# A change to a kernel

A Trainium2 kernel in raw Bass. Each change is traced through the code before it is run; then its result is given, and at the end why.

## The inputs

From the reference program:

~~~python
D_MODEL = 1024
BATCH = 1
SEQ = 512
DEPTH = 2
MLA_HEADS = 4
QK_NOPE_DIM = 128
QK_ROPE_DIM = 64
QK_HEAD_DIM = QK_NOPE_DIM + QK_ROPE_DIM
V_HEAD_DIM = 128
Q_LORA_RANK = 256
KV_LORA_RANK = 128
ROPE_THETA = 10000.0
SB_HEADS = 4
SB_HEAD_DIM = 128
D_FF = 2816
CONV_WIDTH = 3
BLOCK_Q = 128
SUB = 16
N_SUB = BLOCK_Q // SUB
EPS = 1e-6
N_MOD = 6
MLA_WIDTH = MLA_HEADS * V_HEAD_DIM
SB_WIDTH = SB_HEADS * SB_HEAD_DIM
IN_SPLITS = (Q_LORA_RANK, KV_LORA_RANK, QK_ROPE_DIM, SB_WIDTH, SB_WIDTH, SB_WIDTH, D_MODEL, D_MODEL)
D_IN = sum(IN_SPLITS)
IN_SPLIT_POINTS = [sum(IN_SPLITS[:i + 1]) for i in range(len(IN_SPLITS) - 1)]
CTX_LEN = 256
GRID_W = 64
N_MIXERS = 2
N_HEADS = 16
N_KV_HEADS = 4
HEAD_DIM = D_MODEL // N_HEADS
KV_GROUP = N_HEADS // N_KV_HEADS
ROPE_PAIRS_PER_AXIS = HEAD_DIM // 4
Q_BLOCK = 128
CONV_WIDTH_2 = 31
CONV_PAD = CONV_WIDTH_2 // 2
D_FF_2 = (((8 * D_MODEL + 2) // 3 + 255) // 256) * 256
N_CONV_LAYERS = (DEPTH + N_MIXERS - 1) // N_MIXERS
def setup_inputs(seed=0):
    out = dict(first_inputs(seed))
    for name, value in second_inputs(seed + 1).items():
        if name != "x":
            out[name + "_2"] = value
    return out
def setup_inputs(seed=0):
    import zlib
    import numpy as np
    out = dict(_drawn_inputs(seed))
    spreads = {}
    factors = {'g_norm1': 8.0,
     'b_in': 6.863,
     'g_q_lat': 8.0,
     'g_kv_lat': 8.0,
     'g_q_head': 8.0,
     'g_k_head': 8.0,
     'g_norm2': 6.708,
     'b_conv': 6.88,
     'conv_b_pw1_2': 64.0,
     'conv_b_dw_2': 200.0,
     'conv_ln_g_2': 23.632,
     'conv_ln_b_2': 64.0,
     'conv_b_pw2_2': 64.0,
     'attn_q_g_2': 64.0,
     'attn_k_g_2': 64.0,
     'ctx_2': 4.085,
     'c_ctx_2': 4.177,
     'b_mod_2': 8.0,
     'norm_g_2': 6.834,
     'conv_w_pw1_2': 2.775,
     'conv_w_dw_2': 2.767,
     'attn_wq_2': 2.731,
     'attn_wk_2': 2.722}
    for name, (base, spread) in spreads.items():
        noise = np.random.default_rng([zlib.crc32(name.encode()), seed]).standard_normal(out[name].shape)
        drawn = base * np.exp(spread * noise) if base else spread * noise
        out[name] = __import__('jax').numpy.asarray(drawn.astype(out[name].dtype))
    for name, factor in factors.items():
        out[name] = (out[name] * factor).astype(out[name].dtype)
    return out
~~~

## The kernel

This version passes the check below. Parts that the changes do not touch are left out, as marked.

~~~python
import math
import numpy as np
import concourse.bass as bass
from concourse import mybir
ALU = mybir.AluOpType
ACT = mybir.ActivationFunctionType
AX = mybir.AxisListType
F32 = mybir.dt.float32
F32R = mybir.dt.float32r
I32 = mybir.dt.int32
P = 128
EPS = 1e-6
# ... lines 13 to 15 left out
class Tally:
    def __init__(self, known):
        self.known = known
        self.at = {}
# ... lines 20 to 22 left out
        self.squares, self.square_free = [], {}
        self.h_reader, self.h_before = [None], {}
        self.tmp_slot = {}
    def mark(self, name, *event, by=1):
        self.raised[name] = self.raised.get(name, 0) + by
        assert (name, event) not in self.at, (name, event)
        self.at[name, event] = self.raised[name]
        return self.sems[name], by
    def ready(self, name, *event):
        if self.known is None:
            return self.sems[name], self.at.get((name, event), 1)
        return self.sems[name], self.known[name, event]
def constants(theta, rope_half, seq, grid_w, pairs):
    i = np.arange(P)
    cols, at = [], {}
    def put(name, a):
        at[name] = (sum(c.shape[1] for c in cols), a.shape[1])
# ... lines 40 to 60 left out
def write(nc, a, out, tally):
    mark, ready = tally.mark, tally.ready
    _, SEQ, D = a["x"].shape
    CTX = a["ctx_2"].shape[1]
    DEPTH = a["w_in"].shape[0]
    KD = D // P
# ... lines 67 to 73 left out
    KVH, HD = 4, 64
# ... lines 75 to 79 left out
    C_QL, C_KV, C_KR, C_Q, C_K, C_V, C_GM, C_GS, _ = CUTS
# ... lines 81 to 89 left out
    RAW, WS, TM = 3, 3, 3
# ... lines 91 to 94 left out
    SV, SY, ST, SR = (sb(n, [SEQ]) for n in ("stat_v", "stat_y", "stat_t", "stat_r"))
    SQ = [sb(f"sq{i}", [SEQ]) for i in range(2)]
# ... lines 97 to 100 left out
    k_ctx = sb("k_ctx", [KVH, CTX])
    v_ctx = sb("v_ctx", [CTX // P, KVH * HD])
    BOTH = SEQ + CTX
# ... lines 104 to 113 left out
    def vector(name, src, n, dup=False):
# ... lines 115 to 142 left out
    VEC = sum(r[1] for r in vec_rows)
    VT = -(-VEC // P)
    vcols = sb("vcols", [VEC])
    def vec(name, i=0, n=1):
        c = vec_at[name] + i
        return vcols[:, c:c + n]
    def const(name, lo=0, n=None):
# ... lines 150 to 156 left out
    def at(name, kb, shape, dt=F32):
# ... lines 158 to 164 left out
    STATS = {"x": (SV, SY, ST, SR), "c": tuple(at(f"ctx_stat{i}", 52 + i, [CTX]) for i in range(4))}
# ... lines 166 to 213 left out
    k_hi, k_lo = at("k_hi", 32, [KVH, SEQ + CTX], F32R), at("k_lo", 44, [KVH, SEQ + CTX], F32R)
    v_hi, v_lo = at("v_hi", 56, [KT, KVH + 2, HD], F32R), at("v_lo", 65, [KT, KVH + 2, HD], F32R)
# ... lines 216 to 224 left out
    Y2 = at("Y2", 32, [KD, SEQ])
# ... lines 226 to 232 left out
    for row, n, src, dup in vec_rows:
# ... lines 234 to 250 left out
    def full(job):
        return ready("bank_full%d" % bank_of[job], *job)
    def free(job):
        return tally.sems["bank_free%d" % bank_of[job]], use_of[job]
# ... lines 255 to 258 left out
    def bank(job, n=SEQ):
        if n > SEQ:
            return banks2(job, n)
        return PS[:, bank_of[job], 0:n]
    def banks2(job, n):
        b = bank_of[job]
        return PS[:, b:b + 2, :].rearrange("p b n -> p (b n)")[:, 0:n]
# ... lines 266 to 274 stand in the diff
            return "x"
        return tag[1][-1] if tag[0] == "post" else "c" if tag[-1] == "c" else "x"
    def h_of(tag):
# ... lines 278 to 280 left out
    def head_in(job):
        return heads_in[attention_jobs.index(job) % len(heads_in)]
    def head_in_free(job):
        return full(("turned", *job)) if job[0] == "v2" else ready("low_parts", job)
    WARM = 8
# ... lines 286 to 292 left out
    SUMMED = ([("n2", l) for l in range(DEPTH)] + [("n1", 1), ("n", 0, "x"), ("post", ("att", "x")), ("post", ("ffn", 1, "x"))]
              + [("post", (*y, x)) for y in (("conv",), ("ffn", 0)) for x in "xc"])
    @block.tensor
    def _(pe):
        def begin(job, ring="work"):
# ... lines 298 to 313 left out
        def slab(key, src, k, w, kind="split"):
# ... lines 315 to 318 left out
            w *= 2 if kind == "twice" else 1
# ... lines 320 to 327 left out
        def gemm(job, w, xh, xl, n, cols=slice(0, P), start=True, stop=True):
# ... lines 329 to 340 left out
        def both(job, w, i, cols, x, c, first, last, streams="xc"):
# ... lines 342 to 346 left out
        def linear_both(job, src, c_tag, kind="split"):
            begin(job, "pair")
            w, hc = slab(job, k_p(src), KD, src.shape[1], kind), h_of(c_tag)
            tally.h_reader[0] = job
            for i in range(KD):
                mm = both(job, w, i, slice(0, P), (Hh[:, i, :], Hl[:, i, :]), (hc[0][:, i, :], hc[1][:, i, :]),
                          i == 0, i == KD - 1)
            mm.then_inc(*fill(job))
            release[job] = full(job)
        def linear_pair_both(tag, *two):
            c_tag = (*tag[:-1], "c")
            hc = h_of(c_tag)
            tally.h_before[tag] = tally.h_before[c_tag] = tally.h_reader[0]
            ws = []
            for job, src, kind in two:
                begin(job, "pair")
                ws.append(slab(job, k_p(src), KD, src.shape[1], kind))
            tally.h_reader[0] = two[1][0]
            for s, t in (("x", tag), ("c", c_tag)):
                for i in range(KD):
                    pe.wait_ge(*ready("h_low", t, i))
                    for (job, _, _), w in zip(two, ws):
                        mm = both(job, w, i, slice(0, P), (Hh[:, i, :], Hl[:, i, :]), (hc[0][:, i, :], hc[1][:, i, :]),
                                  i == 0, i == KD - 1, s)
                        if s == "c" and i == KD - 1:
                            mm.then_inc(*fill(job))
                            release[job] = full(job)
# ... lines 374 to 390 left out
        def stat(job, parts, n, matrix="ones"):
            for ev, lo, hi, first, final in parts:
                if first:
                    begin(job, "stat" if stream(job) == "x" else "mod")
                pe.wait_ge(*ready("squares", ev))
                i = len(tally.squares) % 2
                tally.squares.append(ev)
                mm = pe.matmul(bank(job, n), const(matrix)[lo:hi, :], SQ[i][lo:hi, 0:n], start=first, stop=final,
# ... lines 399 to 405 left out
        def summed_stat(tag, c, n):
            job, ev = ("ss", tag), (tag, c)
            if c > 0:
                i = len(tally.squares) % 2
                tally.squares.append(ev)
                tally.square_free[ev] = lambda: ready("sums", ev)
            if c == KD - 1:
                begin(job, "stat" if stream(job) == "x" else "mod")
                pe.wait_ge(*ready("sums", (tag, c - 1)))
                pe.matmul(bank(job, n), const("ones"), STATS[stream(job)][0][:, 0:n], start=True, stop=False,
                          skip_group_check=True)
                pe.wait_ge(*ready("squares", ev))
                pe.matmul(bank(job, n), const("ones"), SQ[i][:, 0:n], start=False, stop=True, skip_group_check=True)\
                  .then_inc(*fill(job))
                tally.square_free[ev] = lambda: full(job)
        def norm_stat(tag, c, n):
            if tag in SUMMED:
# ... lines 423 to 434 stand in the diff
            if holder.get(b):
                pe.wait_ge(*free(holder[b]))
            holder[b] = None
            for _ in range(count):
                pe.matmul(PS[:, b, :], const("ident"), cst[:, 0:512], start=True, stop=True)
        queue, pace = [], [0, 1]
        def start_mods(b, l, every):
            blocks = range(1 if (b, l) == (1, 0) else 0, MOD_BLOCKS)
            for k in blocks:
                for r in range(KD):
                    queue.append(("rows", (b, l, k), r))
# ... lines 446 to 464 left out
        def mods():
            pace[0] += 1
            if queue and pace[0] % pace[1] == 0:
                what, block_of, r = queue.pop(0)
                if what == "rows":
# ... lines 470 to 477 left out
                elif what == "turn":
# ... lines 479 to 528 left out
        def down(name, w_src, half, n, stat_tag):
            for j in range(KD):
                job = (*name, half, j)
                begin(job)
                for p, (lo, hi) in enumerate(PARTS):
                    key = (*job, p)
                    w = slab(key, k_p(w_src[(half * FH + lo) * P:(half * FH + hi) * P, j * P:(j + 1) * P]), hi - lo, P)
                    if j == 0:
                        pe.wait_ge(*ready("g_low", *name, half * FH + hi - 1))
# ... lines 538 to 549 left out
        def conv_both():
            for j in range(KD):
                w = {x: a["conv_w_pw1_2"][0, :, c0 + j * P:c0 + (j + 1) * P] for x, c0 in (("a", 0), ("g", D))}
                if j == 0:
                    linear_pair_both(("n", 0, "x"), *((("pw1" + x, "x", j), w[x], "split") for x in "ag"))
                else:
                    for x in "ag":
                        linear_both(("pw1" + x, "x", j), w[x], ("n", 0, "c"))
                    quad_taps(j - 1)
            for c in range(KD):
                if c == KD - 1:
                    quad_taps(c)
                for s, ring in (("x", "stat"), ("c", "mod")):
# ... lines 563 to 565 left out
                    at_s = slice(0, SEQ) if s == "x" else slice(C_AT, SPAN)
# ... lines 567 to 570 left out
            for s in ("x", "c"):
                pre(("ln", s), NS[s])
            pw2 = lambda j: a["conv_w_pw2_2"][0, :, j * P:(j + 1) * P]
            linear_pair_both(("ln", "x"), *((("pw2", "x", j), pw2(j), "split") for j in range(2)))
            for j in range(1, KD):
                if j > 1:
                    linear_both(("pw2", "x", j), pw2(j), ("ln", "c"))
                norm_stats(("post", ("conv", "x")), j - 1)
            norm_stats(("post", ("conv", "x")), KD - 1)
        def quad_taps(j):
# ... lines 581 to 585 left out
            for at_s, o in ((slice(0, SEQ), PS[:, b, :]), (slice(C_AT, SPAN), PS[:, b + 1, PAD:PAD + CTX])):
# ... lines 587 to 591 left out
                                       skip_group_check=True)
            mm.then_inc(*fill(job))
        def pre(tag, n):
            for c in range(KD):
# ... lines 596 to 611 stand in the diff
                one, two = i - 1, i - 2
                if one < len(jobs):
                    if jobs[one][0] == "v2":
                        values_turned(jobs[one], SEQ)
# ... lines 616 to 622 stand in the diff
                    job = ("swap2", name, g)
                    begin(job)
                    pe.wait_ge(*ready("head_scaled", *jobs[two]))
                    pe.matmul(bank(job), const("swap_pair"), head_in(jobs[two])[:, :],
                              start=True, stop=True).then_inc(*fill(job))
        def ctx_key_stat(g):
            stat(("ss", "k2", "c", g), [(("k2", "c", g), 0, P, True, True)], CTX, "blocks")
        def values_turned(job, n):
            begin(("turned", *job))
            pe.wait_ge(*free(("v2", "x", job[-1]) if job[0] == "v2" else job))
            for t in range(n // P):
                c = slice(t * P, (t + 1) * P)
# ... lines 635 to 637 left out
        def latents(l):
            w_in, tag = a["w_in"][l], ("n1", l)
            linear_pair(tag, SEQ, (("kv", l), w_in[:, C_KV:C_KR], "split"), (("kr", l), w_in[:, C_KR:C_Q], "twice"))
# ... lines 641 to 644 left out
            stat(("ss", "kv", l), [(("kv", l), 0, P, True, True)], SEQ)
            stat(("ss", "ql", l), [(("ql", l, j), 0, P, j == 0, j == QL - 1) for j in range(QL)], SEQ)
            for j in range(HEADS):
                linear(("q", l, j), ("q", l, j), w_in[:, C_Q + j * P:C_Q + (j + 1) * P], SEQ)
        def up_latents(l):
# ... lines 650 to 652 left out
            for h in range(HEADS):
                job = ("kn", l, h)
                begin(job)
                c = slice(2 * h * P, (2 * h + 1) * P)
                three(bank(job), w[0][:, 0, c], w[1][:, 0, c], kv_h[:, :], kv_l[:, :], True, True).then_inc(*fill(job))
            wv = [x[:, 0, :].rearrange("p (h two c) -> p h two c", h=HEADS, two=2)[:, :, 1, :] for x in w]
            for t in range(QT):
                job, tile = ("vm", l, t), slice(t * P, (t + 1) * P)
# ... lines 661 to 668 left out
            for pair in range(2):
# ... lines 670 to 676 left out
                for h in range(2):
                    job = ("qn", l, 2 * pair + h)
                    begin(job)
                    gemm(job, w, ql_h, ql_l, SEQ, slice(h * P, (h + 1) * P)).then_inc(*fill(job))
                job = ("qr", l, pair)
                begin(job)
                gemm(job, w, ql_h, ql_l, SEQ, slice(2 * P, 3 * P)).then_inc(*fill(job))
# ... lines 684 to 787 left out
        def merge(l):
            w_in, tag = a["w_in"][l], ("n1", l)
            for p in range(KD // 2):
# ... lines 791 to 793 left out
                for b, w_src, yh, yl in (("bm", "w_branch_mla", yml_h, yml_l), ("bs", "w_branch_sb", ysb_h, ysb_l)):
# ... lines 795 to 798 left out
                    for i in range(2):
                        job = (b, l, 2 * p + i)
                        begin(job)
                        gemm(job, w, yh, yl, SEQ, slice(i * P, (i + 1) * P)).then_inc(*fill(job))
# ... lines 803 to 883 left out
        def vec_columns(tiles, event):
            pe.wait_ge(*ready(event))
            for v0 in range(tiles[0], tiles[-1] + 1, 4):
                job = ("vec", v0)
                begin(job)
                for v in range(v0, min(v0 + 4, tiles[-1] + 1)):
                    rows = min(P, VEC - v * P)
# ... lines 891 to 944 left out
        for t in range(QT):
            for half in range(2):
                job = ("out_t", t, half)
                begin(job)
                if t == 0 and half == 0:
                    pe.wait_ge(*ready("x_new", ("ffn", 1, "x"), KD - 1))
# ... lines 951 to 968 left out
    def _(dve):
# ... lines 970 to 977 left out
        def after(inst, name, *event):
            inst.then_inc(*mark(name, *event))
            return tally.sems[name], tally.at[name, event]
        def own(inst):
            chain_n[0] += 1
            return after(inst, "dve_chain", chain_n[0])
        def ahead(key):
            for k, i in slabs_ahead(key, done):
# ... lines 986 to 989 left out
                _, low = halves(slab_of[k], raw[number[k] % RAW], Wl[i])
                dve.wait_ge(*ready("w_high", k))
                dve.tensor_tensor(low, src, high.bitcast(F32), ALU.subtract).then_inc(*mark("w_low", k))
# ... lines 993 to 1016 left out
        def tmp(event, ring="one"):
# ... lines 1018 to 1042 left out
        def sum_squares(tag, c):
            if 0 < c < KD - 1:
                s, ev = stream(("ss", tag)), (tag, c)
                v, n = STATS[s][0], NS[s]
                dve.wait_ge(*ready("squares", ev))
# ... lines 1048 to 1051 left out
        def scaled(o, x, g, n, rows=slice(0, P), s="x"):
            return dve.scalar_tensor_tensor(o, x, g, STATS[s][3][rows, 0:n], ALU.mult, ALU.mult)
        def norm_to_h(tag, n, g, sh, gains=None, ring="one"):
# ... lines 1055 to 1060 left out
            def low(c):
# ... lines 1062 to 1095 left out
        def post_norm(tag, n, src, gg, ring="one"):
# ... lines 1097 to 1117 left out
        def conv_both():
            dve.wait_ge(*full(("dn", 1, DEPTH - 1, "x", 1, KD - 1)))
# ... lines 1120 to 1188 left out
        def ffn_both():
            norms_to_h("f", 0)
            for lo, hi in F_GROUPS:
                for f in range(lo, hi):
# ... lines 1193 to 1198 left out
                    dve.tensor_tensor(o[:, 0:BOTH], SL[f % 2][:, :], bank(u3, BOTH), ALU.mult).then_inc(*empty(u3))
                    dve.wait_ge(*ready("g_high", "both", f))
                    low_of(gb_l[:, f % 4, :], gb_h[:, f % 4, :], i, BOTH, "g_low", "both", f)
                for j in range(KD):
# ... lines 1203 to 1205 left out
                    if lo > 0:
                        dve.wait_ge(*full(job))
                        dve.wait_ge(*free(("dn_both", 0, j)))
                        dve.tensor_tensor(YB[:, j, :], YB[:, j, :], bank(job, BOTH), ALU.add).then_inc(*empty(job))
# ... lines 1210 to 1212 left out
            post_norms(("ffn", 0), 0, 9)
        def ffn_2(l, s):
# ... lines 1215 to 1217 left out
            for half in range(2):
# ... lines 1219 to 1228 left out
                for j in range(KD):
# ... lines 1230 to 1232 left out
                    if half == 1:
# ... lines 1234 to 1236 left out
                        sum_squares(("post", ("ffn", l, s)), j - 1)
            post_norm(("ffn", l, s), n, Y, lambda c: col(2, l, s, 9, c))
# ... lines 1239 to 1244 left out
        def rope(job, buf, n):
# ... lines 1246 to 1248 left out
            t = own(dve.tensor_tensor(buf, buf, turnC[:, 0:n], ALU.mult))
# ... lines 1250 to 1253 left out
        def attention_inputs():
            norms_to_h("n", 1, "one")
            dve.wait_ge(*ready("turn_in"))
            jobs = attention_jobs
            for i in range(len(jobs) + 3):
                if i < len(jobs):
                    ahead(jobs[i])
                if 1 <= i <= len(jobs):
                    if jobs[i - 1][0] == "v2":
                        values_low(jobs[i - 1], SEQ)
# ... lines 1264 to 1270 stand in the diff
                    rope(("swap2", name, g), head_in(jobs[i - 2])[:, :], SEQ)
                if i >= 3 and jobs[i - 3][0] != "v2":
                    low_parts(jobs[i - 3])
        def values_low(job, n):
            c = job[-1]
            dve.wait_ge(*ready("v_high", c))
            o, first = slice(3 * c, 3 * c + 2), slice(3 * c, 3 * c + 1)
            t = after(dve.tensor_tensor(v_lo[:, 0:QT, o, :], bank(("turned", *job), n).rearrange("p (t g d) -> p t g d", t=QT, g=2),
                                        v_hi[:, 0:QT, o, :].bitcast(F32), ALU.subtract), "v_low", c)
            dve.wait_ge(*t)
            for v in (v_hi, v_lo):
                i = dve.tensor_copy(v[:, 0:QT, 3 * c + 2:3 * c + 3, :], v[:, 0:QT, first, :].bitcast(F32))
            i.then_inc(*empty(("turned", *job)))
        def low_parts(job):
            name, _, g = job
# ... lines 1286 to 1292 stand in the diff
                    i = dve.tensor_tensor(q_parts[at_l, 2 * g + e, :], src[at_h, :],
                                          q_parts[at_h, 2 * g + e, :].bitcast(F32), ALU.subtract)
            i.then_inc(*mark("low_parts", job))
        def head_norm(job, n):
            name, s, g = job
            x = head_in(job)[:, :] if s == "x" else k_ctx[:, g, :]
            rstd(("ss", *job), n, HD)
            sr["x"] = after(scaled(x, x, vec("q_g" if name == "q2" else "k_g"), n), "head_scaled", *job)
        def vec_columns(tiles):
            for v0 in range(tiles[0], tiles[-1] + 1, 4):
                job = ("vec", v0)
                lo, hi = v0 * P, min(v0 + 4, tiles[-1] + 1) * P
                hi = min(hi, VEC)
                dve.wait_ge(*full(job))
                dve.tensor_copy(vcols[:, lo:hi], bank(job, hi - lo)).then_inc(*empty(job))
                dve.wait_ge(*free(job))
        def half_angles():
            dve.wait_ge(*ready("sines"))
            t = own(dve.tensor_tensor(turnC[:, :], turnC[:, :], turnC[:, :], ALU.mult))
            dve.wait_ge(*t)
            own(dve.tensor_scalar(turnC[:, :], turnC[:, :], -2.0, 1.0, ALU.mult, ALU.add))
            t = own(dve.tensor_scalar(turnS[:, :], turnS[:, :], const("sign_half"), None, ALU.mult))
            dve.wait_ge(*t)
        own(dve.memset(PS[:, 7, :], 0.0))
# ... lines 1317 to 1319 left out
        t = own(dve.tensor_copy(angle[:, :], pos_i[:, :]))
        dve.wait_ge(*t)
        t = own(dve.tensor_scalar(angle[:, :], angle[:, :], const("inv_freq"), None, ALU.mult))
        dve.wait_ge(*t)
        t = own(dve.tensor_scalar(turns[:, :], angle[:, :], 1.0 / (2 * math.pi), None, ALU.mult))
        for op in (ALU.add, ALU.subtract):
            dve.wait_ge(*t)
            t = own(dve.tensor_scalar(turns[:, :], turns[:, :], MAGIC, None, op))
# ... lines 1328 to 1330 left out
        for c in (c1, c2, c3):
            dve.wait_ge(*t)
            t = own(dve.scalar_tensor_tensor(angle[:, :], turns[:, :], -c, angle[:, :], ALU.mult, ALU.add))
# ... lines 1334 to 1336 left out
        def first_gains():
# ... lines 1338 to 1340 left out
            dve.wait_ge(*gain(DER[1, 0][:, 0:KD, 0], MOD[1, 0][:, KD:2 * KD, 0], vec(("g1", 0), 0, KD), True))
        for l in range(DEPTH):
# ... lines 1343 to 1387 left out
            for pair in range(0, HEADS, 2):
# ... lines 1389 to 1407 left out
                for h in heads:
                    for i, (lo, n) in enumerate(((0, 512), (off[1], 512), (off[2], 256))):
# ... lines 1410 to 1412 left out
                        dve.tensor_tensor(z, z, bank(job, n), ALU.subtract).then_inc(*empty(job))
# ... lines 1414 to 1523 left out
        for n in range(len(tiles) + 8):
# ... lines 1525 to 1537 left out
            if 0 <= n - 5 < len(tiles):
# ... lines 1539 to 1541 left out
                dve.tensor_tensor(pt2_lo[u % 2][:, 0:QT, cols], bank(job).rearrange("p (k c) -> p k c", c=P),
                                  pt2_hi[u % 2][:, 0:QT, cols].bitcast(F32), ALU.subtract).then_inc(*empty(job))
                if n % 2 == 0:
                    dve.wait_ge(*ready("pt2_high", "ctx", u))
                    dve.tensor_tensor(pt2_lo[u % 2][:, QT:, :], bank(("pt2_ctx", u)).rearrange("p (k c) -> p k c", k=KT - QT),
                                      pt2_hi[u % 2][:, QT:, :].bitcast(F32), ALU.subtract).then_inc(*empty(("pt2_ctx", u)))
            if n >= 11 and n % QT == 3:
                h = (n - 11) // QT
                rows = slice(h % 2 * HD, (h % 2 + 1) * HD)
                dve.wait_ge(*ready("y2_high", h))
                dve.tensor_tensor(y2_l[rows, h // 2, :], bank(("y2", h))[rows, :], y2_h[rows, h // 2, :].bitcast(F32),
                                  ALU.subtract).then_inc(*empty(("y2", h)))
        for j in range(KD):
            ahead(("wo2", j))
            sum_squares(("post", ("att", "x")), j - 1)
        post_norm(("att", "x"), SEQ, Y2, lambda c: col(2, 1, "x", 8, c))
# ... lines 1558 to 1563 left out
    def _(act):
# ... lines 1565 to 1568 left out
        def own(inst):
            chain_n[0] += 1
            inst.then_inc(*mark("act_chain", chain_n[0]))
            return tally.sems["act_chain"], chain_n[0]
        def ahead(key):
            for k, i in slabs_ahead(key, done):
# ... lines 1575 to 1579 left out
                act.activation(high, src, ACT.Copy).then_inc(*mark("w_high", k))
        table_set = [None]
        def ln_and_exp():
            if table_set[0] != LN_AND_EXP:
                act.preload_act_table_set(LN_AND_EXP)
                table_set[0] = LN_AND_EXP
        def silu(o, src, **kw):
            table_set[0] = None
            return act.activation(o, src, ACT.Silu, **kw)
        def evict(job, o, n, func=ACT.Copy, bias=None, scale=1.0):
            if func in (ACT.Silu, ACT.Sigmoid):
                table_set[0] = None
# ... lines 1592 to 1617 stand in the diff
            act.activation(y[:, 0:n], y[:, 0:n], ACT.Exp, scale=-0.5).then_inc(*mark("stat_y", job))
        def tb(event):
            return TMP[tally.tmp_slot.get(event, ("one", 0))]
        def col(b, l, s, what, c):
            v = 1 if s == "c" else 0
            return MOD[b, l][:, what * KD + c, v:v + 1]
        def norm_to_h(tag, n, sh, between=None):
            root(("ss", tag), n)
            if stream(("ss", tag)) == "x":
# ... lines 1627 to 1631 left out
            for c in range(KD):
                act.wait_ge(*ready("h_pre", tag, c))
                act.activation(h_of(tag)[0][:, c, 0:n], tb(("h", tag, c))[:, 0:n], ACT.Identity, bias=sh(c))\
# ... lines 1635 to 1640 left out
        def squares_of_x(tag, n, ready_of):
            for c in range(KD):
                act.wait_ge(*ready_of(c))
                square((tag, c), XS["c" if tag[-1] == "c" else "x"][:, c, 0:n], n)
        def conv_both():
            norms_to_h("n", 0, lambda c: free(("x_t", "c", c)))
            for j in range(KD):
# ... lines 1648 to 1650 left out
                    act.wait_ge(*free(("pw1a", "x", j - 2)))
                evict(("pw1g", "x", j), SL[j % 2][:, :], BOTH, ACT.Sigmoid, vec("b_pw1", KD + j))
            where = {"x": slice(0, SEQ), "c": slice(C_AT, SPAN)}
            for s in ("x", "c"):
# ... lines 1655 to 1660 stand in the diff
            for s in ("x", "c"):
                for c in range(KD):
                    act.wait_ge(*ready("ln_pre", ("ln", s), c))
                    o = tb((("ln", s), c))[:, 0:NS[s]]
                    act.wait_ge(*own(silu(o, o, bias=vec("ln_b", c))))
                    act.activation(h_of(("ln", s))[0][:, c, :], o, ACT.Copy).then_inc(*mark("h_high", ("ln", s), c))
# ... lines 1667 to 1675 stand in the diff
            square((("post", (*tag, "x")), j), YB[:, j, 0:SEQ], SEQ)
            square((("post", (*tag, "c")), j), YB[:, j, SEQ:], CTX)
        def ffn_both():
            norms_to_h("f", 0, lambda c: ready("x_new", ("conv", "c"), c))
            for lo, hi in F_GROUPS:
                for f in range(lo, hi):
# ... lines 1682 to 1685 left out
                    evict(u1, SL[f % 2][:, :], BOTH, ACT.Silu)
# ... lines 1687 to 1690 left out
                    high_of(gb_h[:, f % 4, :], ("g", f), BOTH, "g_high", "both", f)
                for j in range(KD):
# ... lines 1693 to 1695 left out
                    if lo == 0:
                        evict(job, YB[:, j, :], BOTH)
                    elif hi == FC:
                        act.wait_ge(*free(job))
                        squares_of_y(("ffn", 0), j)
            for s in ("x", "c"):
                root(("ss", ("post", ("ffn", 0, s))), NS[s])
        def high_of(o, event, n, name, *e):
            act.activation(o, tb(event)[:, 0:n], ACT.Copy).then_inc(*mark(name, *e))
        def ffn_2(l, s):
            n, tag, name = NS[s], ("f", l, s), ("dn", 2, l, s)
            norm_to_h(tag, n, lambda c: col(2, l, s, 3, c))
            for half in range(2):
# ... lines 1709 to 1719 left out
                for j in range(KD):
# ... lines 1721 to 1725 left out
                    else:
                        act.wait_ge(*free(job))
                        square((("post", ("ffn", l, s)), j), Y[:, j, 0:n], n)
            root(("ss", ("post", ("ffn", l, s))), n)
        def attention_inputs():
            norms_to_h("n", 1, lambda c: ready("x_new", ("ffn", 0, "c"), c))
# ... lines 1732 to 1738 stand in the diff
                    ahead(job)
                    o = head_in(job)[:, :]
                    if i >= len(heads_in):
                        act.wait_ge(*head_in_free(jobs[i - len(heads_in)]))
                    if name != "q2":
                        act.wait_ge(*full(job))
                        act.activation(k_ctx[:, c, :] if name == "k2" else vt_c[c][:, :], bank(job, BOTH)[:, SEQ:], ACT.Copy)
                    evict(job, o, SEQ)
                    if name != "v2":
                        act.wait_ge(*free(job))
                        square(job, o, SEQ)
                if 1 <= i <= len(jobs):
                    if jobs[i - 1][0] != "v2":
                        root(("ss", *jobs[i - 1]), SEQ)
                    else:
                        c = jobs[i - 1][-1]
                        turned = ("turned", *jobs[i - 1])
                        act.wait_ge(*full(turned))
# ... lines 1757 to 1763 stand in the diff
        def high_parts(job):
            name, _, g = job
# ... lines 1766 to 1772 stand in the diff
            i.then_inc(*mark("high_parts", job))
        for i, (o, src) in enumerate(pieces[0]):
            act.dma_start(o, src).then_inc(*mark("vec_in", *([i] if i + 1 < len(pieces[0]) else []), by=16))
        act.wait_ge(*ready("c_in"))
# ... lines 1777 to 1783 left out
        own(act.activation(turnC[:, :], angle[:, :], ACT.Sin, scale=0.5))
        act.activation(turnS[:, :], angle[:, :], ACT.Sin).then_inc(*mark("sines"))
        load_x("x")
        squares_of_x(("n1", 0), SEQ, lambda c: free(("x_t", "x", c)))
        for l in range(DEPTH):
            b_in = lambda c: vec(("b_in", l), c // P) if c < C_KR else vec(("b_rest", l), (c - C_Q) // P)
            norm_to_h(("n1", l), SEQ, lambda c: col(1, l, "x", 0, c))
# ... lines 1791 to 1793 left out
            evict(("kr", l), kr0[:, :], SEQ, ACT.Identity, vec(("b_kr", l)))
# ... lines 1795 to 1798 left out
            square(("kv", l), kv[:, :], SEQ)
            for j in range(QL):
                act.wait_ge(*free(("ql", l, j)))
                square(("ql", l, j), ql[:, j, :], SEQ)
            root(("ss", "kv", l), SEQ)
# ... lines 1804 to 1809 left out
            root(("ss", "ql", l), SEQ)
# ... lines 1811 to 1841 left out
            for pair in range(0, HEADS, 2):
# ... lines 1843 to 1845 left out
                for h in heads:
                    o = tl[h % 2][:, :]
                    act.wait_ge(*ready("minus_abs", l, h))
                    act.wait_ge(*own(act.activation(o, o, ACT.Exp)))
                    act.activation(o, o, ACT.Ln, bias=1.0).then_inc(*mark("log_part", l, h))
# ... lines 1851 to 1854 left out
                for h in heads:
                    act.wait_ge(*full(("ysb", l, h)))
                    act.activation(ysb_h[:, h, :], bank(("ysb", l, h)), ACT.Copy).then_inc(*mark("ysb_high", l, h))
            tiles = [(h, i) for h in range(HEADS) for i in range(QT)]
            scale = float(NOPE + ROPE) ** -0.5
            for n in range(len(tiles) + 4):
# ... lines 1861 to 1874 left out
                if n - 3 >= 0 and (n - 3) % QT == QT - 1:
                    h = (n - 3) // QT
                    act.wait_ge(*full(("ym", l, h)))
                    act.activation(yml_h[:, h, :], bank(("ym", l, h)), ACT.Copy).then_inc(*mark("ym_high", l, h))
# ... lines 1879 to 1896 left out
            for half in range(2):
                for f in range(half * FH, (half + 1) * FH):
                    if f >= 2:
                        act.wait_ge(*ready("hidden", l, f - 2))
                    for s in range(2):
# ... lines 1902 to 1904 left out
                        act.activation(cv[f % 2][s][:, :], bank(job), ACT.Identity, bias=vec(("b_conv", l), s * FC + f),
                                       scale=vec(("w_conv", l), 2 * 2 * FC + s * FC + f))\
# ... lines 1907 to 1913 left out
                for j in range(KD):
# ... lines 1915 to 1917 left out
                    if half == 1:
                        act.wait_ge(*free(job))
                        square((("n1", l + 1) if l + 1 < DEPTH else ("n", 0, "x"), j), X[:, j, :], SEQ)
# ... lines 1921 to 1923 left out
        squares_of_x(("f", 0, "x"), SEQ, lambda c: ready("x_new", ("conv", "x"), c))
        ffn_both()
        squares_of_x(("n", 1, "x"), SEQ, lambda c: ready("x_new", ("ffn", 0, "x"), c))
        attention_inputs()
        tiles = [(h, i) for h in range(G_HEADS) for i in range(QT)]
        scale = float(HD) ** -0.5
        for n in range(len(tiles) + 7):
            if n < len(tiles):
# ... lines 1932 to 1936 left out
                act.activation(p2[n % 5][:, :], banks2(job, SEQ + CTX), ACT.Exp, bias=nm[n % 3], scale=scale,
                               accum_out=rs2[n % 5]).then_inc(*empty(job))
            if 0 <= n - 4 < len(tiles):
                job, u = ("pt2", *tiles[n - 4]), (n - 4) // 2
                cols = slice(n % 2 * P, (n % 2 + 1) * P)
# ... lines 1942 to 1944 left out
                act.activation(pt2_hi[u % 2][:, 0:QT, cols], bank(job).rearrange("p (k c) -> p k c", c=P), ACT.Copy)\
                   .then_inc(*mark("pt2_high", n - 4))
                if n % 2 == 1:
                    act.wait_ge(*full(("pt2_ctx", u)))
                    act.activation(pt2_hi[u % 2][:, QT:, :], bank(("pt2_ctx", u)).rearrange("p (k c) -> p k c", k=KT - QT),
                                   ACT.Copy).then_inc(*mark("pt2_high", "ctx", u))
            if n >= 10 and n % QT == 2:
                h = (n - 10) // QT
                rows = slice(h % 2 * HD, (h % 2 + 1) * HD)
                act.wait_ge(*full(("y2", h)))
# ... lines 1955 to 1963 stand in the diff
        for t in range(QT):
            evict(("out_t", t, 0), x_out[t][:, 0:512], 512)
    @block.gpsimd
    def _(pool):
        for i, (o, src) in enumerate(pieces[1]):
            pool.dma_start(o, src).then_inc(*mark("vec_in_rest", *([i] if i + 1 < len(pieces[1]) else []), by=16))
        for d, one in enumerate(slabs):
# ... lines 1971 to 1973 left out
            _, low = halves(one, raw[d % RAW], Wl[d % WS])
            pool.wait_ge(*ready("w_high", one[0]))
            pool.tensor_tensor(low, src, high.bitcast(F32), ALU.subtract).then_inc(*mark("w_low_pool", one[0]))
        w_dw = vec("w_dw", 0, TAPS * KD).rearrange("p (t j) -> p t j", j=KD)
# ... lines 1978 to 1984 left out
        pool.wait_ge(*full(("dn", 1, DEPTH - 1, "x", 1, KD - 1)))
# ... lines 1986 to 1989 left out
            fold = const("fold").unsqueeze(1).unsqueeze(1).broadcast_to([P, QUADS, 4, 32])
            pool.tensor_tensor(WQ[j % 2][:, :, :, :], fold, w, ALU.mult).then_inc(*mark("tap_weights", j))
        def own(inst, *event):
# ... lines 1993 to 2003 stand in the diff
                v_h = own(pool.tensor_copy(v_hi[:, QT:, o, :], src), "v", c, o.start)
                pool.wait_ge(*v_h)
                i = pool.tensor_tensor(v_lo[:, QT:, o, :], src, v_hi[:, QT:, o, :].bitcast(F32), ALU.subtract)
        own(i)
# ... lines 2008 to 2013 left out
    def _(sp):
# ... lines 2015 to 2023 left out
        for i, (o, src) in enumerate(loads):
# ... lines 2025 to 2027 left out
        def load_slab(n, src, k, w, key):
            o = raw[n % RAW][:, 0:k * w].rearrange("p (k c) -> p k c", k=k)
            for lo, hi, piece in src:
                last = [] if hi == w else [lo]
                sp.dma_start(o[:, :, lo:hi], piece).then_inc(*mark("raw_in%d" % (n % RAW), key, *last, by=16))
# ... lines 2033 to 2049 left out
        before = None
        for n, (key, src, k, w, kind) in enumerate(slabs):
# ... lines 2052 to 2060 left out
            if key == ("up", DEPTH - 1, 0, 1):
                sp.wait_ge(*full(("wo", DEPTH - 1, KD - 1)))
                load_x("c")
            if key == ("up", DEPTH - 1, 0, 0):
                sp.wait_ge(*ready("rotated", ("swap", "q", DEPTH - 1, 1)))
# ... lines 2066 to 2106 left out
~~~

## The check

Each version is built for the chip and then run in the instruction-level simulator with its race detector on. The run must end, and the outputs must be finite and agree with the reference within bounds. A version can fail by a data race, a semaphore race, a deadlock, NaN or inf, wrong values, a read of memory that it has not written, or a refusal by the build. The simulator fills memory that was never written with NaN and refuses most reads of bytes that still belong to an earlier tile.

## Change 1, to the kernel above

~~~diff
--- before.py
+++ after.py
@@ -266,9 +266,9 @@
     MOD_BLOCKS = 6 * D // MOD_COLS
     mod_units, mod_events, mods_at = [], [], {}
     sums_over = {}
-    attention_jobs = ([("k2", "x", g) for g in range(KVH)] + [("v2", "x", i) for i in range(2)]
+    attention_jobs = ([("k2", "x", p) for p in range(KVH // 2)] + [("v2", "x", i) for i in range(2)]
                       + [("q2", "x", j) for j in range(KD)])
-    CTX_HEADS = KVH + 2
+    CTX_HEADS = KVH // 2 + 2
     def stream(job):
         tag = job[1]
         if not isinstance(tag, tuple):
@@ -423,12 +423,16 @@
                 summed_stat(tag, c, n)
             else:
                 stat(("ss", tag), [((tag, c), 0, P, c == 0, c == KD - 1)], n)
-            if c == KD - 1 and stream(("ss", tag)) == "x":
-                keep_warm()
+            if c == KD - 1 and tag in WARM_AFTER:
+                keep_warm(WARM_AFTER[tag])
         def norm_stats(tag, c):
             for s in ("x", "c"):
                 one = (tag[0], (*tag[1][:-1], s)) if tag[0] == "post" else (*tag[:-1], s)
                 norm_stat(one, c, NS[s])
+        WARM_AFTER = {**{(n, l): WARM for n in ("n1", "n2") for l in range(DEPTH)}, ("n", 0, "x"): WARM,
+                      ("ln", "c"): 4, ("f", 0, "c"): 4, ("n", 1, "c"): 4, ("f", 1, "x"): WARM,
+                      **{("post", (y, l, "x")): WARM for y, l in (("ffn", 0), ("ffn", 1))},
+                      ("post", ("conv", "x")): WARM, ("post", ("att", "x")): WARM}
         def keep_warm(count=WARM):
             b = turn_of["work"]
             turn_of["work"] = (b + 1) % 6
@@ -596,16 +600,14 @@
                 norm_stat(tag, c, n)
         def attention_inputs():
             tag, c_tag = ("n", 1, "x"), ("n", 1, "c")
-            wk = lambda g: a["attn_wk_2"][0, :, g * HD:(g + 1) * HD]
-            linear_pair_both(tag, *((("k2", "x", g), wk(g), "twice") for g in range(2)))
+            wk = lambda p: a["attn_wk_2"][0, :, p * P:(p + 1) * P]
+            linear_pair_both(tag, *((("k2", "x", p), wk(p), "split") for p in range(2)))
             jobs = attention_jobs
             stat(("ss", *jobs[0]), [(jobs[0], 0, P, True, True)], SEQ, "blocks")
             for i in range(2, len(jobs) + 2):
                 if i < len(jobs):
                     name, _, g = job = jobs[i]
-                    if name == "k2":
-                        linear_both(job, wk(g), c_tag, "twice")
-                    elif name == "v2":
+                    if name == "v2":
                         linear_both(job, a["attn_wv_2"][0, :, g * P:(g + 1) * P], c_tag)
                     else:
                         linear(job, job, a["attn_wq_2"][0, :, g * P:(g + 1) * P], SEQ)
@@ -616,7 +618,7 @@
                         values_turned(("v2", "c", jobs[one][-1]), CTX)
                     else:
                         stat(("ss", *jobs[one]), [(jobs[one], 0, P, True, True)], SEQ, "blocks")
-                if 0 <= i - CTX_HEADS < KVH:
+                if 0 <= i - CTX_HEADS < KVH // 2:
                     ctx_key_stat(i - CTX_HEADS)
                 if jobs[two][0] != "v2":
                     name, _, g = jobs[two]
@@ -1264,7 +1266,7 @@
                         copy_tokens(("v2", "c", jobs[i - 1][-1]), CTX)
                     else:
                         head_norm(jobs[i - 1], SEQ)
-                if 0 <= i - CTX_HEADS < KVH:
+                if 0 <= i - CTX_HEADS < KVH // 2:
                     head_norm(("k2", "c", i - CTX_HEADS), CTX)
                 if 2 <= i < len(jobs) + 2 and jobs[i - 2][0] != "v2":
                     name, _, g = jobs[i - 2]
@@ -1286,7 +1288,11 @@
             src = head_in(job)
             dve.wait_ge(*ready("high_parts", job))
             if name == "k2":
-                i = dve.tensor_tensor(k_lo[:, g, 0:SEQ], src[:, :], k_hi[:, g, 0:SEQ].bitcast(F32), ALU.subtract)
+                for e in range(2):
+                    at_e = slice(e * HD, (e + 1) * HD)
+                    for d in range(2):
+                        i = dve.tensor_tensor(k_lo[d * HD:(d + 1) * HD, 2 * g + e, 0:SEQ], src[at_e, :],
+                                              k_hi[at_e, 2 * g + e, 0:SEQ].bitcast(F32), ALU.subtract)
             else:
                 for e in range(2):
                     at_h, at_l = slice(e * HD, (e + 1) * HD), slice((1 - e) * HD, (2 - e) * HD)
@@ -1592,26 +1598,28 @@
             act.wait_ge(*full(job))
             kw = {} if bias is None else {"bias": bias}
             act.activation(o, bank(job, n), func, scale=scale, **kw).then_inc(*empty(job))
-        def square(event, src, n, rows=slice(0, P)):
+        def square(event, src, n, rows=slice(0, P), bias=0.0):
+            if event[1] == KD - 2 and ("ss", event[0]) in sums_over:
+                ln_and_exp()
             if event[0] in SUMMED and event[1] == 0:
                 job = ("ss", event[0])
                 if sums_over[job][1]:
                     act.wait_ge(*sums_over[job][1])
-                act.activation(STATS[stream(job)][0][:, 0:n], src, ACT.Square).then_inc(*mark("squares", event))
+                act.activation(STATS[stream(job)][0][:, 0:n], src, ACT.Square, bias=bias).then_inc(*mark("squares", event))
                 return
             i = sq_n[0]
             assert tally.squares[i] == event, (tally.squares[i], event)
             if i >= 2:
                 act.wait_ge(*tally.square_free[tally.squares[i - 2]]())
-            act.activation(SQ[i % 2][rows, 0:n], src, ACT.Square).then_inc(*mark("squares", event))
+            act.activation(SQ[i % 2][rows, 0:n], src, ACT.Square, bias=bias).then_inc(*mark("squares", event))
             sq_n[0] += 1
         def root(job, n):
             count, newton = sums_over[job]
             y = STATS[stream(job)][1]
+            ln_and_exp()
             act.wait_ge(*full(job))
             if newton:
                 act.wait_ge(*newton)
-            ln_and_exp()
             act.activation(y[:, 0:n], bank(job, n), ACT.Ln, scale=1.0 / count, bias=const("eps"))\
                .then_inc(*mark("stat_ln", job))
             act.wait_ge(*ready("stat_ln", job))
@@ -1655,6 +1663,7 @@
                 for c in range(KD):
                     act.wait_ge(*(free(("mean", s)) if c == KD - 1 else ready("centred", s, c)))
                     square((("ln", s), c), CV[:, c, where[s]], NS[s])
+            for s in ("x", "c"):
                 root(("ss", ("ln", s)), NS[s])
             ahead(first_slab(("ln", "x")))
             act.wait_ge(*full(tally.h_before["ln", "x"]) if tally.h_before.get(("ln", "x")) else full(("pw1g", "x", KD - 1)))
@@ -1667,9 +1676,10 @@
             for j in range(KD):
                 job = ("pw2", "x", j)
                 ahead(job)
+                act.wait_ge(*full(job))
+                for x, lo, hi in (("x", 0, SEQ), ("c", SEQ, BOTH)):
+                    square((("post", ("conv", x)), j), bank(job, BOTH)[:, lo:hi], hi - lo, bias=vec("b_pw2", j))
                 evict(job, YB[:, j, :], BOTH, ACT.Identity, vec("b_pw2", j))
-                act.wait_ge(*free(job))
-                squares_of_y(("conv",), j)
             for s in ("x", "c"):
                 root(("ss", ("post", ("conv", s))), NS[s])
         def squares_of_y(tag, j):
@@ -1732,7 +1742,7 @@
             jobs = attention_jobs
             for i in range(len(jobs) + 3):
                 g = i - CTX_HEADS
-                if 0 <= g < KVH:
+                if 0 <= g < KVH // 2:
                     square(("k2", "c", g), k_ctx[:, g, :], CTX)
                 if i < len(jobs):
                     name, _, c = job = jobs[i]
@@ -1757,7 +1767,7 @@
                         act.activation(v_hi[:, 0:QT, 3 * c:3 * c + 2, :],
                                        bank(turned).rearrange("p (t g d) -> p t g d", t=QT, g=2), ACT.Copy)\
                            .then_inc(*mark("v_high", c))
-                if 0 <= g < KVH:
+                if 0 <= g < KVH // 2:
                     root(("ss", "k2", "c", g), CTX)
                 if i >= 3 and jobs[i - 3][0] != "v2":
                     high_parts(jobs[i - 3])
@@ -1766,7 +1776,9 @@
             src = head_in(job)
             act.wait_ge(*ready("rotated", ("swap2", name, g)))
             if name == "k2":
-                i = act.activation(k_hi[:, g, 0:SEQ], src[:, :], ACT.Copy)
+                for e in range(2):
+                    for d in range(2):
+                        i = act.activation(k_hi[d * HD:(d + 1) * HD, 2 * g + e, 0:SEQ], src[e * HD:(e + 1) * HD, :], ACT.Copy)
             else:
                 for e in range(2):
                     i = act.activation(q_parts[e * HD:(e + 1) * HD, 2 * g + e, :], src[e * HD:(e + 1) * HD, :], ACT.Copy)
@@ -1955,9 +1967,9 @@
                 act.activation(y2_h[rows, h // 2, :], bank(("y2", h))[rows, :], ACT.Copy).then_inc(*mark("y2_high", h))
         for j in range(KD):
             ahead(("wo2", j))
+            act.wait_ge(*full(("wo2", j)))
+            square((("post", ("att", "x")), j), bank(("wo2", j)), SEQ)
             evict(("wo2", j), Y2[:, j, :], SEQ)
-            act.wait_ge(*free(("wo2", j)))
-            square((("post", ("att", "x")), j), Y2[:, j, :], SEQ)
         root(("ss", ("post", ("att", "x"))), SEQ)
         squares_of_x(("f", 1, "x"), SEQ, lambda c: ready("x_new", ("att", "x"), c))
         ffn_2(1, "x")
@@ -1993,11 +2005,17 @@
             inst.then_inc(*mark("ctx_parts", *event))
             return ready("ctx_parts", *event)
         pool.wait_ge(*ready("x_new", ("ffn", 0, "x"), KD - 1))
-        pool.wait_ge(*ready("head_scaled", "k2", "c", KVH - 1))
+        pool.wait_ge(*ready("head_scaled", "k2", "c", KVH // 2 - 1))
         pool.wait_ge(*free(("turned", "v2", "c", 1)))
-        k = own(pool.tensor_copy(k_hi[:, :, SEQ:], k_ctx[:, :, :]), "k")
-        pool.wait_ge(*k)
-        pool.tensor_tensor(k_lo[:, :, SEQ:], k_ctx[:, :, :], k_hi[:, :, SEQ:].bitcast(F32), ALU.subtract)
+        for e in range(2):
+            at_e = slice(e * HD, (e + 1) * HD)
+            src = k_ctx[at_e, 0:KVH // 2, :]
+            for d in range(2):
+                pool.wait_ge(*own(pool.tensor_copy(k_hi[d * HD:(d + 1) * HD, e::2, SEQ:], src), "k", e, d))
+            for d in range(2):
+                low = pool.tensor_tensor(k_lo[d * HD:(d + 1) * HD, e::2, SEQ:], src, k_hi[at_e, e::2, SEQ:].bitcast(F32),
+                                         ALU.subtract)
+                pool.wait_ge(*own(low, "k_low", e, d))
         for c in range(2):
             v = v_ctx[:, :, c * P:(c + 1) * P].rearrange("p t (g d) -> p t g d", g=2)
             for o, src in ((slice(3 * c, 3 * c + 2), v), (slice(3 * c + 2, 3 * c + 3), v[:, :, 0:1, :])):
~~~

### Trace

1. Hunks in order:
   - `attention_jobs` drops from 14 to 12 (2 k2, 2 v2, 8 q2), and `CTX_HEADS` from 6 to 4.
   - `keep_warm` is keyed by `WARM_AFTER` and touches a work bank.
   - PE key weights become two 128-column "split" slabs.
   - The PE and DVE context trips shrink to `KVH // 2`.
   - DVE `low_parts` writes `k_lo` halves by e, d.
   - ACT `square` gains a bias and an early `ln_and_exp()`; `root` loads its table before its waits.
   - The ln roots follow both streams' squares.
   - The pw2 and wo2 squares read PSUM before the eviction, and the wait on `free` goes.
   - ACT trips shrink, and `high_parts` writes `k_hi` halves.
   - Pool splits the context keys by half into `k_hi`/`k_lo`, on `ctx_parts`.

2. Key layout. Slab p covers columns 128p to 128p+127, so head 2p lies on partitions 0-63 and head 2p+1 on 64-127. `k_hi[d half, 2g+e] = src[e half]` gives, for g=1, e=1, head 3 in both halves. Heads 0 to 3 × two halves are all written. The "blocks" sum and `swap_pair` already serve the q2 jobs, which also hold two heads. `k_g` and the turn tables were applied to duplicated halves before, so they fit both heads.

3. Does `low_parts` read unwritten bytes? It reads `k_hi[at_e, 2g+e]`, the d=e copy from `high_parts`. Four activations precede the single increment; ScalarE is strict FIFO, and the q path signals the same way with two. Both SBUF inputs start at e·64, the same quadrant, and only the output moves. Legal and ordered.

4. Order of squares. PE: k0, k1 (i=2), none at i=3, ctx0 (i=4), q0 then ctx1 (i=5), q1 (i=6). ACT: k0 (i=0), k1 (i=1), at i=4 ctx0 then q0, at i=5 ctx1 then q1. The sequences match, so the assertion in `square` holds. Last trip: PE ends at i=13 with the stat of jobs[11] at i=12; ACT squares q7 at i=11.

5. Can i=4 deadlock? ACT squares ctx0 after the k0 stat frees its SQ slot, then waits for q0, which PE issues before `ctx_key_stat(0)`. PE's turn of v2 1 waits for ACT's eviction at i=3. ACT's root of ctx0 then finds its sum. DVE's `head_norm` of ctx0 follows from `stat_y`. At i=5 the roots are q0 then ctx1 on ACT, and DVE normalises in that order. No cycle appears.

6. Is `k_ctx` still good? Slot 0 is written at ACT i=0 and squared at i=4, slot 1 at i=1 and i=5. Evictions with waits on `free` lie between. Slots 2 and 3 are not written, and Pool reads `0:KVH // 2` only.

7. Do earlier `k_hi`/`k_lo` writes hit live bytes? `k_lo` spans 44 to 56 KB and `ctx_stat` sits at 52 to 55. The context stats' last use in `norms_to_h("n", 1, ...)` precedes the loop on DVE itself; the context key sums go by `stream`, which reads "k2", not a tuple, and so takes the x stats. ACT's first `high_parts` comes at i=3, after evicting v2 1, the last reader of the context h. Nothing there is overtaken.

8. Pool. `e::2` names heads e and e+2, two entries, matching pairs 0 and 1 of `src`. Each copy is waited on before the next instruction, which covers the lack of a barrier between Q7 cores that the Trainium skill's GPSIMD reference warns of. The low subtraction has both inputs on `at_e`. The output is shifted by 64 partitions when d differs from e; the Trainium skill does not say outright whether Pool may do so. Its instruction form carries a start per operand, but this stays a risk. The events ("k", e, d) and ("k_low", e, d) are unique. A consumer that named the old event "k" would be in lines left out.

9. Pool's start: `head_scaled` of ctx1 is marked at DVE i=5, after ctx0 at i=4. `free(("turned", "v2", "c", 1))` is kept. Both pairs are normalised by then.

10. The pw2 squares. ACT waits on `full(job)`, squares 0:512 and 512:768 with bias `b_pw2`, then evicts; `empty` fires from the eviction, after both squares on the FIFO queue. Square(x+b) equals the square of what YB receives. What replaces the order YB → squares → sums → `post_norm`? The final eviction precedes both roots on ACT, so `stat_y` comes after it. wo2 is the same with one root. Any earlier YB read would be in the left-out part of `post_norm`.

11. Does delaying the eviction block the bank? From j=2 on, square j waits for the DVE sum of j-1, which waits for squares j-1 already issued and for DVE's own sum before it. At j=7 it waits for sum 6, issued by DVE before it needs the root. SQ alternation stays x, c, as PE records. Closed.

12. Table loads: `event[1] == KD - 2` is 6. Events ("kv", l) have l of 0 or 1, and ("k2", "c", g) has a string, so those do not trigger. Silu and Sigmoid reset `table_set`, so a later root reloads. Square, Copy and Identity are used beside Ln/Exp in the passing flow.

13. The ln roots. Would squares of c need DVE work that waits on root x? The ACT waits are `ready("centred", s, c)` and `free(("mean", s))`. PE computes both means before `pre`, but the DVE order of centring and rstd lies in lines left out. PE runs x stats then c stats, agreeing with ACT. x and c stats are separate buffers. No printed line makes a cycle.

14. `keep_warm`: ln, f0 and n1 move from x to c with no work job printed between, so `turn_of` keeps its sequence. It still waits `free(holder[b])`. All holders at that point were evicted before the squares that PE just consumed. Two fewer swap jobs keep the parity of the six-bank ring.

15. No fault is established. The riskiest access is the YB/Y2 eviction after its square, closed by ACT's FIFO order before `root` marks `stat_y`. The remaining doubts are the unseen DVE ln order, unseen waits by job name, and Pool's partition shift. The forecast is a pass.

Verdict before the run: it passes the check (chance of passing: 79 in 100).

### Result

The version passed the check. It also gave the right result on a Trainium2 chip.

## Why change 1 passed

A near version failed with a data race:

~~~text
RaceCondition: Serialization hazard (Pool instruction with Q7 core 0 reading SBUF partitions 64-79 then Pool instruction with Q7 core 4 reading SBUF partitions 64-79): the earlier instruction is Pool instruction #330 and engine Pool is only synchronized with Pool instructions through #328 when the current instruction issues; two Q7 cores both reading, or both writing, the same 16 SBUF partitions at the same time can corrupt data and hang the Pool engine (seen on trn2 hardware). Make the Pool engine wait for the earlier instruction's completion before it issues the current one.
Earlier instruction:
[cut]
~~~

From that version to this one:

~~~diff
--- before.py
+++ after.py
@@ -2012,9 +2012,9 @@
             src = k_ctx[at_e, 0:KVH // 2, :]
             for d in range(2):
-                k = own(pool.tensor_copy(k_hi[d * HD:(d + 1) * HD, e::2, SEQ:], src), "k", e, d)
-            pool.wait_ge(*k)
+                pool.wait_ge(*own(pool.tensor_copy(k_hi[d * HD:(d + 1) * HD, e::2, SEQ:], src), "k", e, d))
             for d in range(2):
-                pool.tensor_tensor(k_lo[d * HD:(d + 1) * HD, e::2, SEQ:], src, k_hi[at_e, e::2, SEQ:].bitcast(F32),
-                                   ALU.subtract)
+                low = pool.tensor_tensor(k_lo[d * HD:(d + 1) * HD, e::2, SEQ:], src, k_hi[at_e, e::2, SEQ:].bitcast(F32),
+                                         ALU.subtract)
+                pool.wait_ge(*own(low, "k_low", e, d))
         for c in range(2):
             v = v_ctx[:, :, c * P:(c + 1) * P].rearrange("p t (g d) -> p t g d", g=2)
~~~

The place most likely to break is Pool's new context-key loop. Its e = 1 source `k_ctx[at_e, 0:KVH // 2, :]` starts at partition 64. The Q7 cores are counted from an operand's start partition, so core 0 reads 64-79 there. The next instruction, the copy into `v_hi[:, QT:, o, :]` from `v_ctx`, starts at partition 0, so its core 4 reads 64-79. By the message, two cores must not both read, or both write, the same 16 partitions at once. The GPSIMD page adds that consecutive Pool instructions are no barrier between cores. The line that closes the gap is `pool.wait_ge(*own(low, "k_low", e, d))`: the last subtraction completes before the copy issues.

In the near version the subtractions had no wait. Pool was synchronised through #328, which fits the e = 1, d = 1 copy with its `pool.wait_ge(*k)`. #330 is then likely the e = 1, d = 1 subtraction, and the reader on core 4 likely the first `v_hi` copy; the printed message does not name the second instruction. The separate wait after each copy is not what this message tests. In the kernel before the change the context-key and value operands all started at partition 0, so each group of 16 partitions stayed with one core and an unwaited subtraction was harmless.

The trace in hindsight. Step 8 came closest. It saw that each copy is waited on and that Pool has no barrier between cores, but it never traced the wait on `k_low` to the following `v_hi` copy, nor saw that a start at 64 moves partitions 64-79 from core 4 to core 0. Its claim that the waits on the copies cover the lack of a barrier between Q7 cores is false: the near version failed after a subtraction, and it is the wait on the last subtraction that covers the hand-over to the `v_hi` copy. Step 15 is false where it says "The riskiest access is the YB/Y2 eviction": the near version shows the riskier place is the Pool loop, kept right by the `k_low` wait. Step 8's doubt about the shifted Pool output is settled by the pass and the chip result; "Its instruction form carries a start per operand" was a guess. Steps 8, 10 and 13 left doubts on left-out lines (consumers of the Pool events, `post_norm`, the ln order); the run showed no failure there.

To carry over. When a change makes a Pool operand start at a partition other than 0, list which core serves each 16-partition group in that instruction and in its Pool neighbours. Where two cores read, or both write, one group, find the completion wait between them.
